# A change to a kernel

A Trainium2 kernel in raw Bass. Each change is traced through the code before it is run; then its result is given, and at the end why.

## The inputs

From the reference program:

~~~python
D_MODEL = 1024
BATCH = 1
SEQ = 256
DEPTH = 2
N_MIXERS = 2
N_RET = (DEPTH + 1) // 2
N_LRU = DEPTH // 2
RET_HEADS = D_MODEL // 256
RET_DK = 256
RET_DV = 2 * RET_DK
RET_QK_W = RET_HEADS * RET_DK
RET_V_W = RET_HEADS * RET_DV
RET_CHUNK = 128
ROPE_BASE = 10000.0
LRU_WIDTH = 1536
LRU_BLOCK = 256
LRU_BLOCKS = LRU_WIDTH // LRU_BLOCK
LRU_CONV = 4
LRU_C = 8.0
D_FF = ((8 * D_MODEL // 3 + 255) // 256) * 256
NORM_EPS = 1e-6
DEPTH_2 = 1
GRID_W = 64
CTX_LEN = 256
D_SSD = D_MODEL
SSD_HEADDIM = 64
SSD_HEADS = D_SSD // SSD_HEADDIM
SSD_GROUPS = 4
SSD_HEADS_PER_GROUP = SSD_HEADS // SSD_GROUPS
SSD_STATE = 128
CONV_W = 5
CHUNK = 128
CONV_DIM = D_SSD + 2 * SSD_GROUPS * SSD_STATE
D_FOURIER = D_MODEL // 2
FOURIER_GROUPS = 4
FOURIER_CH = D_FOURIER // FOURIER_GROUPS
D_MIX = D_SSD + D_FOURIER
D_PROJ = D_SSD + CONV_DIM + 2 * SSD_HEADS + D_FOURIER
N_EXPERT_GROUPS = 4
EXPERTS_PER_GROUP = 8
N_EXPERTS = N_EXPERT_GROUPS * EXPERTS_PER_GROUP
TOP_K_INNER = 2
def setup_inputs(seed=0):
    out = dict(first_inputs(seed))
    for name, value in second_inputs(seed + 1).items():
        if name != "x":
            out[name + "_2"] = value
    return out
def setup_inputs(seed=0):
    import zlib
    import numpy as np
    out = dict(_drawn_inputs(seed))
    spreads = {}
    factors = {'lru_gate_b': 14.461,
     'ctx_2': 4.232,
     'norm1_2': 2.885,
     'conv_b_2': 8.0,
     'd_skip_2': 200.0,
     'ssd_norm_2': 3.546,
     'b_rg_2': 21.957,
     'b_re_2': 18.345,
     'norm2_2': 3.251}
    for name, (base, spread) in spreads.items():
        noise = np.random.default_rng([zlib.crc32(name.encode()), seed]).standard_normal(out[name].shape)
        drawn = base * np.exp(spread * noise) if base else spread * noise
        out[name] = jnp.asarray(drawn.astype(out[name].dtype))
    for name, factor in factors.items():
        out[name] = (out[name] * factor).astype(out[name].dtype)
    return out
~~~

## The kernel

This version passes the check below. Parts that the changes do not touch are left out, as marked.

~~~python
from contextlib import ExitStack
import numpy as np
import concourse.bass as bass
from concourse import mybir
F32 = mybir.dt.float32
F32R = mybir.dt.float32r
I32 = mybir.dt.int32
ALU = mybir.AluOpType
ACT = mybir.ActivationFunctionType
AX_X = mybir.AxisListType.X
P = 128
T = 256
# ... lines 13 to 30 left out
NE = NG * NJ
# ... lines 32 to 35 left out
BPC = 8
CHUNK = BPC * P
SPLIT = 3
RING = 6
# ... lines 40 to 64 left out
SLOT = [u % DENSE_SLOTS for u in range(DENSE)]
TURN = [SLOT[:u].count(SLOT[u]) for u in range(DENSE)]
DENSE_USES = [SLOT.count(i) for i in range(RING)]
# ... lines 68 to 82 left out
EXPERT_UNITS = 3 * NE
BODY = 24
# ... lines 85 to 119 left out
for _m in range(KX):
    _seq.append(("ssd_xs", _m))
    _seq.append(("turn_b", _m) if _m < TURN_LAG else ("turn", _m - TURN_LAG))
for _m in range(KB // 2):
    _seq.append(("ssd_b", _m))
    _seq.append(("turn", KX - TURN_LAG + _m))
# ... lines 126 to 155 left out
def two_blocks(nc, a, out):
    ctx = ExitStack()
    with ctx:
        def sb(name, shape, dt=F32):
            x = ctx.enter_context(nc.sbuf_tensor(name, shape, dt))
            base[name] = nc.sbuf_base - 4 * int(np.prod(shape[1:]))
# ... lines 162 to 168 left out
        ring = [sb(f"ring{s}", [P, UNIT]) for s in range(RING)]
# ... lines 170 to 283 left out
        slot_full = [sem(f"slot_full{i}") for i in range(RING)]
        x_in = [sem(f"x_in{j}") for j in range(4)]
        first_in = [sem(f"first_in{j}") for j in range(4)]
        slot_used = [sem(f"slot_used{i}") for i in range(RING)]
        bank_full = [sem(f"bank_full{i}") for i in range(ROT)]
        bank_read = [sem(f"bank_read{i}") for i in range(ROT)]
        s = {n: sem(n) for n in (
            "ld_vec", "rtok_full", "rtok_ready", "g_ready", "gate_hi", "gate_lo",  "ld_glob", "ld_ret", "ld_ssd", "ld_ctx", "ld_wdt", "ld_wfour", "ld_route", "four_hi_ready", "y_hi_ready", "y_lo_ready", "dev_ready", "rtk_ready", "bias_ready",
            "ones_set", "csil_zero", "csil_ready", "w_hi_ready", "w_lo_ready", "chunk_used", "in_hi_ready", "in_lo_ready",
            "sq_ready", "osq_ready", "osum_ready", "sum_ready", "silu_ready", "hid_ready", "gy_ready", "pool_ready", "pool_step", "stats_full", "rstd_ready", "scaled_ready", "h_ready", "x_ready", "rope_done",
            "on_ready", "omv_ready", "osd_ready", "pads_zero", "uc_ready", "tap_ready", "lsp_dve", "lsp_act", "a_ready",
            "th_ready", "lsq_arg", "lsq_ready", "g_done", "go_hi_ready", "go_ready", "mod_full", "wt_ready", "ctx_sum", "ctx_full", "ctx_dev", "ctx_rstd", "ctx_v", "ctx_w", "ctx_hi_ready", "ctx_lo_ready", "coef_ready", "wdt_hi_ready", "wdt_lo_ready", "center_ready", "x_mod",
            "dt_dve", "dt_act", "dt_ready", "xw_ready", "xd_ready", "rl_ready", "cl_ready", "ce_ready", "dec_ready",
            "m_ready", "y_ready", "exp_arg", "exp_ready", "msk_ready", "count_full", "route_ready", "moe_init",
            "eq_ready", "sel_ready", "gath_full", "xg_ready", "sc_full", "sc_free", "gu_full", "gs_ready",
            "hs_ready", "ht_full", "ht_ready", "y_full", "yp_ready", "ylo_ready", "thi_ready", "gcol_ready", "out_done", "held_in", "dve_step", "act_step")}
        def bank(t):
            return ps[:, t % ROT, :]
        def await_room(pe, t):
            if t >= ROT:
                pe.wait_ge(bank_read[t % ROT], t // ROT)
        def await_full(eng, t):
            eng.wait_ge(bank_full[t % ROT], t // ROT + 1)
        def await_read(eng, t):
            eng.wait_ge(bank_read[t % ROT], t // ROT + 1)
        def chunks_by(name, j):
            first, count = CHUNK_AT[name]
            if name == "ret_v":
                return first + 4 * (j + 1) + 2
            if name == "ret_out" or name.startswith("ffn_out"):
                return min(first + -(-2 * (j + 1) * (KV if name == "ret_out" else KF) // BPC) + 2, CHUNK_AT["mix_out"][0])
            if name in OUTER and j < 4:
                return first + 10 + j // 2
            upto = first + 2 * (j + 1) + 2
            return min(upto, first + count) if name == "lru_y" else upto
        def await_unit(eng, u):
            if u:
                eng.wait_ge(slot_full[SLOT[u]], 16 * (TURN[u] + (SLOT[u] != 0)))
            else:
                for j in range(4):
                    eng.wait_ge(first_in[j], 16)
        OUTPUTS = ("ret_out", "ffn_out0", "lru_out", "ffn_out1")
        NORMS = [("ret", 0), ("x", 0), ("ffn", 0), ("x", 1), ("lru", 0), ("x", 2), ("ffn", 1), ("x", 3), ("v", 0), ("h", 0),
                 ("h", 1)]
        def await_norm(eng, n):
            kind, i = NORMS[n]
            if kind == "ffn":
                await_read(eng, TILE[f"ffn_in{i}", KF - 1])
            elif kind == "ret":
                eng.wait_ge(s["rope_done"], 2 * HEADS)
            elif kind == "lru":
                eng.wait_ge(s["pool_ready"], KL)
            elif kind == "v":
                eng.wait_ge(s["scaled_ready"], KD)
            else:
                eng.wait_ge(s["h_ready"] if kind == "h" else s["x_ready"], KD * (i + 1))
        block = ctx.enter_context(nc.Block())
        @block.sync
        def _(sp):
            sp.dma_start(vec[:, :], a["vec"]).then_inc(s["ld_vec"], 16)
            for j, piece in enumerate(("x", "w", "x", "w", "x", "x", "w", "w")):
                if piece == "x":
                    n = (0, None, 1, None, 2, 3)[j]
                    sp.dma_start(X[:, 2 * n:2 * n + 2, :], a["x"][:, 2 * n:2 * n + 2, :]).then_inc(x_in[n], 16)
                else:
                    n = (None, 0, None, 1, None, None, 2, 3)[j]
                    part = slice(n * CHUNK, (n + 1) * CHUNK)
                    sp.dma_start(ring[0][:, part], a["dense"][0][:, part]).then_inc(first_in[n], 16)
            for u in range(1, DENSE):
                if TURN[u]:
                    sp.wait_ge(slot_used[SLOT[u]], TURN[u])
                if u == DENSE - 1:
                    await_full(sp, TILE["state", SG_ - 1])
                sp.dma_start(ring[SLOT[u]][:, :], a["dense"][u]).then_inc(slot_full[SLOT[u]], 16)
            def load_expert(n, unit):
                i = EXPERT_SLOT[n]
                sp.dma_start(ring[i][:, :], a["experts"][bass.ds(unit, 1)].rearrange("u p n -> (u p) n")).then_inc(
                    slot_full[i], 16)
            def expert_rest(done):
                def turn(b, first):
                    for n in range(first, RING):
# ... lines 365 to 379 stand in the diff
                else:
                    if EXPERT_SLOT[n] == FOUR_SLOT:
                        sp.wait_ge(s["chunk_used"], MIX0 + FG)
                    sp.wait_ge(slot_used[EXPERT_SLOT[n]], DENSE_USES[EXPERT_SLOT[n]])
                load_expert(n, n)
            expert_rest(0)
            sp.wait_ge(s["route_ready"], 1)
            n_rounds = sp.value_load(rounds[0:1, 0:1], min_val=1, max_val=T // CAP)
            with sp.If(n_rounds > 1):
                with sp.Fori(1, n_rounds) as r:
                    for n in range(RING):
                        early = 1 if n == RING - 1 else 0
                        sp.wait_ge(slot_used[EXPERT_SLOT[n]], r * (EXPERT_UNITS // RING) + (DENSE_USES[EXPERT_SLOT[n]] + early))
                        load_expert(n, n)
                    expert_rest(r * (EXPERT_UNITS // RING))
            for j in range(4):
                sp.wait_ge(s["h_ready"], KD + 2 * j + 2)
                sp.dma_start(out[:, 2 * j:2 * j + 2, :], H[:, 2 * j:2 * j + 2, :]).then_inc(s["out_done"], 16)
            sp.wait_ge(s["out_done"], 64)
        @block.gpsimd
        def _(pool):
            steps = [0]
            def settle(x):
                x.then_inc(s["pool_step"], 1)
                steps[0] += 1
                pool.wait_ge(s["pool_step"], steps[0])
            def sum_squares(i):
                for j in range(1, 4):
                    pool.wait_ge(s["sq_ready"], 4 * i + j + 1)
                    settle(pool.tensor_tensor(out=sq2[:, 0:2, :], in0=sq2[:, 0:2, :], in1=sq2[:, 2 * j:2 * j + 2, :],
                                              op=ALU.add))
                pool.tensor_tensor(out=sq2[:, 0, :], in0=sq2[:, 0, :], in1=sq2[:, 1, :], op=ALU.add).then_inc(
                    s["sum_ready"], 1)
            rstd2 = rstd[:, :].unsqueeze(1).to_broadcast([P, 2, T])
            sum_squares(0)
            await_unit(pool, 2)
            pool.dma_start(cst[:, :], a["ret_cst"]).then_inc(s["ld_ret"], 16)
            pool.dma_start(iota[:, :], a["glob"][:, 0:CAP]).then_inc(s["ld_glob"], 16)
            pool.dma_start(ident[:, :], a["glob"][:, CAP:CAP + P]).then_inc(s["ld_glob"], 16)
            pool.dma_start(upper[:, :], a["glob"][:, CAP + P:CAP + 2 * P]).then_inc(s["ld_glob"], 16)
            pool.dma_start(wdt[:, :, :], a["wdt"]).then_inc(s["ld_wdt"], 16)
            sum_squares(1)
            pool.dma_start(cx, a["ctx"]).then_inc(s["ld_ctx"], 16)
            sum_squares(2)
            pool.wait_ge(s["rstd_ready"], 5)
            for j in range(KL):
                await_read(pool, TILE["lru_u", j] if j < KL // 2 else TILE["lru_y", j - KL // 2])
                v = upad[:, 2 * j:2 * j + 2, LPAD:] if j < KL // 2 else gy[:, 2 * j - KL:2 * j - KL + 2, :]
                pool.tensor_tensor(out=v, in0=v, in1=rstd2, op=ALU.mult).then_inc(s["pool_ready"], 1)
            sum_squares(3)
            pool.wait_ge(s["ld_ctx"], 16)
            settle(pool.tensor_tensor(out=sqc, in0=cx, in1=cx, op=ALU.mult))
            settle(pool.tensor_tensor(out=sqc[:, 0:4, :], in0=sqc[:, 0:4, :], in1=sqc[:, 4:8, :], op=ALU.add))
            settle(pool.tensor_tensor(out=sqc[:, 0:2, :], in0=sqc[:, 0:2, :], in1=sqc[:, 2:4, :], op=ALU.add))
            pool.tensor_tensor(out=sqc[:, 0, :], in0=sqc[:, 0, :], in1=sqc[:, 1, :], op=ALU.add).then_inc(s["ctx_sum"], 1)
            pool.wait_ge(s["ctx_rstd"], 1)
            for j in range(4):
                c2 = cx[:, 2 * j:2 * j + 2, :]
                pool.tensor_tensor(out=c2, in0=c2, in1=lnb.unsqueeze(1).to_broadcast([P, 2, T]), op=ALU.mult).then_inc(s["ctx_v"], 1)
            for j in range(4):
                pool.wait_ge(s["ctx_hi_ready"], 2 * j + 2)
                pool.tensor_tensor(out=ctx_lo[:, 2 * j:2 * j + 2, :], in0=cx[:, 2 * j:2 * j + 2, :],
                                   in1=ctx_hi[:, 2 * j:2 * j + 2, :].bitcast(F32), op=ALU.subtract).then_inc(s["ctx_lo_ready"], 1)
            sum_squares(4)
            pool.wait_ge(s["mod_full"], 12)
            pool.dma_start(wr[0], a["wroute"][:, 0:4, :]).then_inc(s["ld_route"], 16)
            pool.dma_start(wfour, a["wfour"].rearrange("p (a b) n -> p a (b n)", a=2)).then_inc(s["ld_wfour"], 16)
            await_full(pool, TILE["ssd_xs", KX - 1])
            pool.dma_start(cst[:, 0:2048], a["ssd_cst"]).then_inc(s["ld_ssd"], 16)
            pool.dma_start(wr[1], a["wroute"][:, 4:8, :]).then_inc(s["ld_route"], 16)
            await_full(pool, TILE["ssd_z", 3])
            for h in range(SH):
                await_read(pool, TILE["row", h])
                if h >= 4:
                    await_full(pool, TILE["y", h // 2 - 2])
                cg = c_lat[:, h // 4:h // 4 + 1, :].to_broadcast([P, 2, T])
                pool.tensor_tensor(out=cut(ce_at[h % 4], 2, T), in0=cut(act2[:, h % 2, :], 2, T), in1=cg, op=ALU.mult).then_inc(
                    s["ce_ready"], 1)
            for j in (1, 2):
                pool.wait_ge(s["sq_ready"], 4 * 6 + j + 1)
# ... lines 460 to 462 left out
        def _(pe):
# ... lines 464 to 745 left out
            def turn(m):
                pe.wait_ge(s["wt_ready"], KB // 2 + m + 1)
                t = TILE["turn", m]
                await_room(pe, t)
                x = xs_both(m)
                turned(t, [x[:, n, tau * P:(tau + 1) * P] for n in range(2) for tau in range(2)])
# ... lines 752 to 760 left out
            for m in range(KX):
# ... lines 762 to 766 left out
                else:
                    turn(m - TURN_LAG)
            for j in range(KB // 2):
                split_gemm("ssd_b", 2 * j + 2, KD, in_hi, in_lo, first_m=2 * j, unit=lambda name, i: release("ssd_xs", 1))
                turn(KX - TURN_LAG + j)
# ... lines 772 to 781 left out
            def dft_tokens(g):
# ... lines 783 to 785 left out
                for n, (tau, part, tab) in enumerate(((0, 0, clx), (1, 0, clx), (0, 1, slx), (1, 1, slx))):
                    lo = tau * 256 + part * P
# ... lines 788 to 849 left out
            for kind, i in head_order():
# ... lines 851 to 865 left out
                else:
# ... lines 867 to 874 left out
                    for part in range(6):
                        for h in (2 * i, 2 * i + 1):
# ... lines 877 to 879 left out
                            x, cols, y = (
# ... lines 881 to 885 left out
                                (state_of[:, 256 + lo:256 + lo + SP_], slice(0, T), ce_at[h % 4][:, T:2 * T]))[part]
                            mm(bank(t)[rows, cols], x, y, part == 0, part == 5,
                               bank_full[t % ROT] if part == 5 and h % 2 else None)
# ... lines 889 to 910 left out
                    y_sums(3)
                n = MIX0 + b // BPC
                if b % BPC == 0:
                    chunk_begin(n)
                wh, wl = (w[:, b % BPC * P:(b % BPC + 1) * P] for w in (part_hi(n), part_lo(n)))
                if c >= KX:
                    xh, xl = four_hi[:, c - KX, :], four_lo[:, c - KX, :]
                    await_read(pe, TILE["dft", 3 * (c - KX) + 2])
                else:
                    xh, xl = y_hi[:, c, :], y_lo[:, c, :]
                    pe.wait_ge(s["y_lo_ready"], c + 1)
                last = c == KX - 1 and m % 2 == 1
                o = bank(t)[:, m % 2 * T:(m % 2 + 1) * T]
                mm(o, wh, xh, c == KX and m % 2 == 0, False)
                mm(o, wh, xl, False, False)
                mm(o, wl, xh, False, last, bank_full[t % ROT] if last else None)
                if last and m > 1:
                    logits(m // 2 - 1)
            chunk_end()
            left.append(slot_used[SLOT[DENSE - 1]])
            logits(3)
            pe.wait_ge(s["sum_ready"], 6)
            pe.wait_ge(s["sq_ready"], 4 * 7)
            for tau in range(2):
                for n, c in enumerate((0, KD - 2, KD - 1)):
                    mm(ps[:, STAT, T + tau:T + tau + 1], SQ[:, c, tau * P:(tau + 1) * P], ones[:, 0:1], n == 0, n == 2,
                       s["rtok_full"] if tau == 1 and n == 2 else None)
            for half in range(2):
                for tau in range(2):
                    tt = TILE["t_tok", 2 * half + tau]
                    await_room(pe, tt)
                    turned(tt, [X[:, 4 * half + c, tau * P:(tau + 1) * P] for c in range(4)])
            t = TILE["route", 1]
            await_room(pe, t)
            pe.wait_ge(s["msk_ready"], 1)
            mm(bank(t)[:, 0:NE], upper[:, :], msk[:, 0, :], True, True)
            mm(bank(t)[:, NE:2 * NE], ones[:, :], msk[:, 0, :], True, False)
            mm(bank(t)[:, NE:2 * NE], upper[:, :], msk[:, 1, :], False, True, bank_full[t % ROT])
            pe.wait_ge(s["dev_ready"], 1)
            mm(ps[:, STAT, T:T + NE], ones[:, :], msk[:, 0, :], True, False)
            mm(ps[:, STAT, T:T + NE], ones[:, :], msk[:, 1, :], False, True, s["count_full"])
            def held_rows(i):
                if i < 5:
                    return cst[:, i * FE:(i + 1) * FE]
                return act2[:, i - 5, :] if i < 7 else lr2[:, :, :].rearrange("p a b -> p (a b)")
            def keep_busy(bk, n):
                for _ in range(2 * n):
                    pe.matmul(ps[:, bk, 0:P], ones[:, :], ones[:, :], start=True, stop=True)
            def scatter(use0, n0, par, end=False):
                for part in range(4):
                    if end and part % 2 == 0:
                        pe.wait_ge(s["ylo_ready"], n_rounds * NE + part // 2)
                        pe.wait_ge(s["yp_ready"], n_rounds * NE + part // 2)
                    if end and part > 1:
                        pe.wait_ge(s["x_ready"], KD * 4 + 2 * (part - 1))
                    else:
                        pe.wait_ge(s["sc_free"], use0 + (n0 + max(part, 1) + 1))
                    for m in range(2):
                        c = 2 * part + m
                        o = ps[:, 6 + (n0 + part) % 2, m * T:(m + 1) * T]
                        mm(o, yp_hi[:, c * P:(c + 1) * P], SGt[:, par, :], True, False)
                        i = mm(o, yp_lo[:, c * P:(c + 1) * P], SGt[:, par, :], False, True)
                    i.then_inc(s["sc_full"], 1)
            def gather(tp, half, first):
                for c in range(4 * half, 4 * half + 4):
                    o = ps[:, first + c % 4 // 2, c % 2 * T:(c % 2 + 1) * T]
                    for tau in range(2):
                        for n, x in enumerate((t_hi, t_lo)):
                            i = mm(o, x[:, tau, c * P:(c + 1) * P], S2[:, tp, tau, :], tau + n == 0, tau + n == 2)
                    if c % 2:
                        i.then_inc(s["gath_full"], 1)
            await_read(pe, TILE["route", 0])
            await_read(pe, TILE["route", 1])
            for half in range(2):
                for tau in range(2):
                    await_read(pe, TILE["t_tok", 2 * half + tau])
                if half == 0:
                    pe.wait_ge(s["eq_ready"], 1)
                gather(0, half, GATHER0[half])
            pe.wait_ge(s["route_ready"], 1)
# ... lines 991 to 1005 stand in the diff
                        release_half(5)
                        for up in range(2):
                            if up:
                                pe.wait_ge(s["yp_ready"], pair * 2 + 1)
# ... lines 1010 to 1016 stand in the diff
                                    w = await_half(2 * up + c // 4)
                                    if c:
                                        release_half(2 * up)
                                if par == 0 and up == 0:
                                    pe.wait_ge(s["xg_ready"], turns * 16 + (8 * tp + c + 1))
                                for e in range(2):
                                    lo = par * P + e * CAP
                                    mm(ps[e * CAP:(e + 1) * CAP, up, :], xg[:, tp, c, lo:lo + CAP],
                                       held_rows(4 * e + c) if held else
                                       w[:, (4 * e + c % 4) * FE:(4 * e + c % 4 + 1) * FE], c == 0, c == KD - 1,
                                       s["gu_full"] if e == 1 and c == KD - 1 else None)
                            release_half(2 * up + 1)
                        pe.wait_ge(s["sc_free"], turns * 20 + (5 * n + 5))
                        for tau in range(2):
                            i = pe.transpose(ps[:, 6 + (5 * n + 4) % 2, tau * P:(tau + 1) * P],
                                             SGb[:, tp, tau, par * P:(par + 1) * P], ident[:, :])
                        i.then_inc(s["sc_full"], 1)
                        pe.wait_ge(s["sel_ready"], turns * 2 + (tp + 2))
                        gather(1 - tp, par, 2)
                        pe.wait_ge(s["hs_ready"], pair + 1)
                        for c in range(KE):
                            i = pe.transpose(ps[:, 0, c * P:(c + 1) * P], hs[:, c * P:(c + 1) * P], ident[:, :])
                        i.then_inc(s["ht_full"], 1)
                        pe.wait_ge(s["ht_ready"], pair + 1)
                        for c in range(KE):
                            if c % 2 == 0:
                                w = await_half(4 + c // 2)
                                if c:
                                    release_half(4)
                            for half in range(2):
                                for e in range(2):
                                    lo = (2 * e + c % 2) * D + half * 512
# ... lines 1049 to 1057 stand in the diff
            norm_sums(squares_of_input(7), 0)
        @block.scalar
        def _(act):
            steps = [0]
            def fn(o, i, f, inc=None, **kw):
                x = act.activation(o, i, f, **kw)
                if inc is not None:
                    x.then_inc(inc, 1)
                return x
            def settle(x):
                x.then_inc(s["act_step"], 1)
                steps[0] += 1
                act.wait_ge(s["act_step"], steps[0])
            def read(t, o, f=ACT.Copy, cols=512, **kw):
                await_full(act, t)
                fn(o, bank(t)[:, 0:cols], f, bank_read[t % ROT], **kw)
            def pairs(v, j):
                return v[:, 2 * j:2 * j + 2, :].rearrange("p a b -> p (a b)")
            def squares(src, ready):
                for j in range(4):
                    ready(j)
                    fn(pairs(SQ, j), pairs(src, j), ACT.Square, s["sq_ready"])
            def inv_rms(n, bk=STAT):
                act.wait_ge(s["stats_full"], n + 1)
                if n:
                    await_norm(act, n - 1)
                settle(fn(lnb[:, :], ps[:, bk, 0:T], ACT.Ln, scale=1.0 / D, bias=col("eps")))
                fn(rstd[:, :], lnb[:, :], ACT.Exp, s["rstd_ready"], scale=-0.5)
            def mixer_last(name):
                t = TILE[name, 3]
                fn(pairs(M, 3), bank(t), ACT.Copy, bank_read[t % ROT])
            def next_input(i, name, units):
                first = CHUNK_AT[name][0]
                if i:
                    inv_rms(2 * i - 1)
                    mixer_last(OUTPUTS[i - 1])
                for j in range(4):
                    for c in (2 * j, 2 * j + 1):
                        if i:
                            act.wait_ge(s["x_ready"], KD * (i - 1) + c + 1)
                        else:
                            act.wait_ge(x_in[j], 16)
                        fn(in_hi[:, c, :], X[:, c, :], ACT.Identity, s["in_hi_ready"], scale=col("norm_g", 2 * i * KD + c))
                        if i == 0 and c == 2 * j and j < 3:
                            weights_hi(j + 1)
                    fn(pairs(sq2, j), pairs(X, j), ACT.Square, s["sq_ready"])
                    if i:
                        weights_hi(first + j + 3)
                for u in units:
                    mod_read(u)
                weights_hi(first + KD)
                inv_rms(2 * i)
            def mod_read(i):
                if i >= 2:
                    act.wait_ge(s["mod_full"], i - 1)
                read(TILE["mod", i], act2[:, i % 2, :])
            def mixer_out(name, before=None):
                for j in range(4):
                    t = TILE[name, j]
                    if before is not None:
                        before(j)
                    if j == 3:
                        fn(small[:, 500:501], col("eps"), ACT.Ln)
                    await_full(act, t)
                    fn(pairs(SQ, j), bank(t), ACT.Square, s["osq_ready"])
                    if j < 3:
                        fn(pairs(M, j), bank(t), ACT.Copy, bank_read[t % ROT])
            def x_after(i):
                return lambda j: act.wait_ge(s["x_ready"], KD * i + 2 * j + 2)
            chunk = [0]
            def weights_hi(upto):
                for n in range(chunk[0], upto):
                    u, lo = CHUNK_UNIT[n]
                    if u:
                        await_unit(act, u)
                    else:
                        act.wait_ge(first_in[n], 16)
                    if n >= SPLIT:
                        act.wait_ge(s["chunk_used"], set_free(n))
                    if n == MIX0:
# ... lines 1138 to 1172 left out
            def gate_hi(h):
                for tau in range(2):
                    await_read(act, TILE[f"t{h}", tau])
                    part = slice(tau * P, (tau + 1) * P)
                    fn(sg_hi[:, 4 * h:4 * h + 4, part], sg[:, 4 * h:4 * h + 4, part], ACT.Copy, s["gate_hi"])
# ... lines 1178 to 1302 left out
            def center_two(name, v, j, first):
                center(TILE[name, j], [v[:, 2 * j + n, :] for n in range(2)], [first + 2 * j + n for n in range(2)])
# ... lines 1305 to 1311 left out
            def turned_tile(m):
                t = TILE["turn", m]
# ... lines 1314 to 1474 left out
            def gathered(tp, half, first, count):
                for n in range(2):
                    act.wait_ge(s["gath_full"], count + (n + 1))
                    for m in range(2):
                        c = 4 * half + 2 * n + m
                        fn(xg[:, tp, c, :], ps[:, first + n, m * T:(m + 1) * T], ACT.Identity, s["xg_ready"],
# ... lines 1481 to 1485 left out
            with act.Fori(0, n_rounds) as r:
                with act.Fori(0, EXPERT_UNITS // BODY) as b:
                    turns = r * (EXPERT_UNITS // BODY) + b
                    for n in range(4):
                        pair, tp, par = turns * 4 + n, n // 2, n % 2
# ... lines 1491 to 1494 left out
                        gathered(1 - tp, par, 2, turns * 8 + (2 * n + 4))
# ... lines 1496 to 1503 left out
        def _(dve):
# ... lines 1505 to 1568 left out
            def next_input(i, name):
                first = CHUNK_AT[name][0]
# ... lines 1571 to 1576 left out
                for j in range(4):
# ... lines 1578 to 1586 left out
                    if j:
                        weights_lo(first + (0, 3, 5, KD)[j])
# ... lines 1589 to 1677 left out
            def modulation():
                settle(modulated(0, 5 * KD))
                for n, (part, which, gain) in enumerate(((4, 0, "norm2"), (1, 0, "norm1"), (1, 1, "norm1"))):
                    stt(coef[:, 2 - n, :], mod[:, part * KD:(part + 1) * KD, which], 1.0, col(gain, 0, KD), ADD, MUL,
# ... lines 1682 to 1710 left out
            first, count = CHUNK_AT["lru_u"][0], CHUNK_AT["lru_u"][1] + CHUNK_AT["lru_y"][1]
            for i in range(KL):
                weights_lo(first + min(count, 10 + (5 * i + 4) // 4))
# ... lines 1714 to 1779 left out
            def taps_two(name, v, j, first):
# ... lines 1781 to 1783 left out
                taps(t, [v[:, 2 * j + n, :] for n in range(2)], [bank(t)[:, n * T:(n + 1) * T] for n in range(2)],
                     [first + 2 * j + n for n in range(2)])
# ... lines 1786 to 1855 left out
            for m in range(KX):
                await_read(dve, TILE["turn", m])
# ... lines 1858 to 1994 left out
            def token_rest(j):
# ... lines 1996 to 1998 left out
                part = slice(half * 512, (half + 1) * 512)
                stt(t_lo[:, tau, part], bank(t), rstd_tok[:, tau:tau + 1], t_hi[:, tau, part].bitcast(F32), MUL, SUB,
# ... lines 2001 to 2014 left out
            def scatter_add(use0, n0, end=False):
                for part in range(4):
                    dve.wait_ge(s["sc_full"], use0 + (n0 + part + 1))
                    for m in range(2):
                        c = 2 * part + m
                        stt(X[:, c, :], ps[:, 6 + (n0 + part) % 2, m * T:(m + 1) * T], mod[:, 5 * KD + c, 0:1], X[:, c, :], MUL,
                            ADD, s["x_ready"] if end else s["sc_free"] if m else None)
# ... lines 2022 to 2066 left out
            with dve.Fori(0, n_rounds) as r:
                with dve.Fori(0, EXPERT_UNITS // BODY) as b:
                    turns = r * (EXPERT_UNITS // BODY) + b
                    for n in range(4):
                        pair, tp, par = turns * 4 + n, n // 2, n % 2
                        if par == 0:
                            select(b * 16 + 8 * tp + 8, 1 - tp, turns * 2 + (tp + 2))
                        scatter_add(turns * 20, 5 * n)
# ... lines 2075 to 2077 left out
                        dve.wait_ge(s["sc_full"], turns * 20 + (5 * n + 5))
# ... lines 2079 to 2081 left out
                        for half in range(2):
                            part = slice(half * 512, (half + 1) * 512)
                            dve.wait_ge(s["yp_ready"], pair * 2 + (2 + half))
                            stt(yp_lo[:, part], ps[:, 4 + half, :], gcol[:, par, :], yp_hi[:, part].bitcast(F32), MUL, SUB,
# ... lines 2086 to 2092 left out
def _units(x):
    n = -(-x.shape[1] // UNIT)
    if n * UNIT != x.shape[1]:
        x = np.concatenate([x, np.zeros((P, n * UNIT - x.shape[1]), x.dtype)], 1)
    return x.reshape(P, n, UNIT).transpose(1, 0, 2)
def _blocks(w, tiles=None):
    kt, mt = w.shape[0] // P, w.shape[1] // P
# ... lines 2100 to 2103 left out
def _outer_blocks(w, tiles=None):
    kt, mt = w.shape[0] // P, w.shape[1] // P
# ... lines 2106 to 2108 left out
    first = x[:, :BPC].transpose(0, 2, 1, 3)
    return _units(np.concatenate([first.reshape(P, -1), x[:, BPC:].reshape(P, -1)], 1))
def _mix_blocks(w):
    kt, mt = w.shape[0] // P, w.shape[1] // P
# ... lines 2113 to 2115 left out
def _third_blocks(w):
    kt, mt = w.shape[0] // P, w.shape[1] // P
    x = w.reshape(kt, P, mt, P).transpose(1, 0, 2, 3)
    return _units(np.concatenate([x[:, :8].reshape(P, -1), x[:, 8:].transpose(0, 2, 1, 3).reshape(P, -1)], 1))
def _rows(w):
    return w.reshape(-1, P, w.shape[1]).transpose(1, 0, 2)
def _cols(x):
    return np.moveaxis(x.reshape(*x.shape[:-1], -1, P), -1, 0).reshape(P, -1)
# ... lines 2124 to 2152 left out
def _layout(i):
# ... lines 2154 to 2182 left out
    dense = np.concatenate([parts[name][first:first + n] for name, first, n in STREAM])
    experts = []
    for e in range(0, NE, 2):
        for name in ("w_eg_2", "w_eu_2", "w_ed_2"):
            halves = [_rows(one[name][0, x]).reshape(P, 2, -1) for x in (e, e + 1)]
            experts.append(_units(np.stack(halves, 2).reshape(P, -1)))
# ... lines 2189 to 2216 left out
    return {
        "vec": vec, "x": _rows(one["x"][0].T), "ctx": _rows(one["ctx_2"][0].T), "dense": dense,
        "experts": np.concatenate(experts), "ret_cst": ret, "ssd_cst": ssd, "glob": glob,
        "wdt": _rows(wi[:, t0:f0]), "wfour": one["w_four_2"][0].transpose(1, 0, 2), "wroute": _rows(wroute),
    }
def kernel(**inputs):
# ... lines 2223 to 2226 left out
    dram = {n[3:]: nc.dram_tensor(n, x.shape, F32, kind="ExternalInput").ap() for n, x in arrays.items()}
# ... lines 2228 to 2231 left out
~~~

## The check

Each version is built for the chip and then run in the instruction-level simulator with its race detector on. The run must end, and the outputs must be finite and agree with the reference within bounds. A version can fail by a data race, a semaphore race, a deadlock, NaN or inf, wrong values, a read of memory that it has not written, or a refusal by the build. The simulator fills memory that was never written with NaN and refuses most reads of bytes that still belong to an earlier tile. The race detector takes semaphore waits and drains, with what follows from them, as order. Queue order serves between TensorE's matmuls and transposes, except in the row-tile case below; on another engine it does not order a compute instruction's write after an earlier compute instruction's read, whatever the distance. It also counts as data races, when nothing orders them, two engines on one PSUM bank and 32-partition quadrant, reads included; two matmuls from different row tiles of one tiling mode into one bank and quadrant; and two Pool instructions in which different Q7 cores both read or both write the same 16 partitions, the cores being counted from each operand's start partition. A wait on an engine's compute instruction covers its earlier compute instructions. Most reads of SBUF or PSUM bytes last written under another tensor's name are refused, padding included.

## Change 1, to the kernel above

~~~diff
--- before.py
+++ after.py
@@ -365,15 +365,15 @@
                         early = 2 if n == RING - 1 else 1
                         sp.wait_ge(slot_used[EXPERT_SLOT[n]], b + done + (DENSE_USES[EXPERT_SLOT[n]] + early))
                         load_expert(n, b * RING + n + RING)
-                with sp.Fori(0, EXPERT_UNITS // RING - 2) as b:
+                turn(0, 1)
+                with sp.Fori(1, EXPERT_UNITS // RING - 1) as b:
                     turn(b, 0)
-                turn(EXPERT_UNITS // RING - 2, 1)
             for n in range(RING):
                 if EXPERT_SLOT[n] == PART_SLOT:
                     sp.wait_ge(s["h_ready"], KD)
                     first = 0
                     for x in (flat_cst, act2[:, :, :].rearrange("p a b -> p (a b)"), lr2[:, :, :].rearrange("p a b -> p (a b)")):
-                        part = a["experts"][EXPERT_UNITS - RING][:, first:first + x.shape[1]]
+                        part = a["experts"][RING][:, first:first + x.shape[1]]
                         sp.dma_start(x, part).then_inc(s["held_in"], 16)
                         first += x.shape[1]
                     sp.wait_ge(s["chunk_used"], CHUNKS)
@@ -991,15 +991,13 @@
             pe.wait_ge(s["moe_init"], 1)
             n_rounds = pe.value_load(rounds[0:1, 0:1], min_val=1, max_val=T // CAP)
             with pe.Fori(0, n_rounds) as r:
-                def four_pairs(b, end):
+                def four_pairs(b, begin):
                     turns = r * (EXPERT_UNITS // BODY) + b
                     for n in range(4):
                         pair, tp, par = turns * 4 + n, n // 2, n % 2
                         def await_half(j):
                             i = EXPERT_SLOT[j]
-                            of_round = EXPERT_UNITS // RING - (j == 0)
-                            pe.wait_ge(slot_full[i], r * (16 * of_round) + b * (16 * BODY // RING)
-                                       + 16 * (DENSE_USES[i] - (i == 0) + n + 1))
+                            pe.wait_ge(slot_full[i], turns * (16 * BODY // RING) + 16 * (DENSE_USES[i] - (i == 0) + n + 1))
                             return ring[i]
                         def release_half(j):
                             left.append(slot_used[EXPERT_SLOT[j]])
@@ -1010,7 +1008,7 @@
                                 pe.wait_ge(s["ylo_ready"], pair * 2 + 1)
                                 scatter(turns * 20, 5 * n, 1 - par)
                             for c in range(KD):
-                                held = end and n == 3 and not up and c < 4
+                                held = begin and n == 1 and not up and c < 4
                                 if held and c == 0:
                                     pe.wait_ge(s["held_in"], 48)
                                 elif c % 4 == 0:
@@ -1049,9 +1047,9 @@
                                     mm(ps[e * CAP:(e + 1) * CAP, 4 + half, :], hT[:, c, e * CAP:(e + 1) * CAP],
                                        w[:, lo:lo + 512], c == 0, c == KE - 1,
                                        s["y_full"] if e == 1 and c == KE - 1 and half == 1 else None)
-                with pe.Fori(0, EXPERT_UNITS // BODY - 1) as b:
+                four_pairs(0, True)
+                with pe.Fori(1, EXPERT_UNITS // BODY) as b:
                     four_pairs(b, False)
-                four_pairs(EXPERT_UNITS // BODY - 1, True)
             keep_busy(1, 3)
             scatter(n_rounds * (5 * NE // 2), 0, 1, True)
             keep_busy(1, 3)
~~~

### Trace

1. The diff, hunk by hunk.
 - Sync, `expert_rest`: the peeled trip moves from last, `turn(14, 1)`, to first, `turn(0, 1)`. The loop runs over b = 1..14. The buffers are the ring slots, the semaphores `slot_used` and `slot_full`.
 - Sync, held part: `a["experts"][EXPERT_UNITS - RING]` becomes `a["experts"][RING]`. The destinations `flat_cst`, `act2`, `lr2` and the semaphore `held_in` stay.
 - PE, `four_pairs(b, begin)` and `await_half`: the term `of_round`, with its `- (j == 0)`, goes. The threshold on `slot_full[i]` becomes `turns * (16 * BODY // RING) + 16 * (DENSE_USES[i] - (i == 0) + n + 1)`.
 - PE, `held`: from `end and n == 3` to `begin and n == 1`.
 - PE, loops: `four_pairs(0, True)` first, then `Fori(1, EXPERT_UNITS // BODY)` with False.

2. Numbers. The printed `N_EXPERTS` is 32 and `NE = NG * NJ` is taken as that; `EXPERT_UNITS` = 96, `RING` = 6, `BODY` = 24. So there are 16 pairs per round, six units per pair, and four bodies of four pairs. `16 * BODY // RING` = 64. `held_rows` takes 5 rows from `cst`, 2 from `act2` and 1 from `lr2`, eight rows of `FE`, which is one unit's eight row blocks `(4 * e + c % 4) * FE`.

3. Which units does the sync engine load? The preload calls `load_expert(n, n)` for n = 0..5, which is pair 0. `turn(0, 1)` loads units b*6 + n + 6 = 7..11, pair 1 without unit 6. The loop over b = 1..14 loads 12..17 up to 90..95, pairs 2 to 15 complete. Unit 6 is the one now in the held buffers, and index `RING` = 6 agrees. PE reads the held rows at body 0, n = 1, `not up`, c < 4, which is pair 1, half 0. Data and reader match.

4. Is the held data ordered before its earlier reader? PE does `pe.wait_ge(s["held_in"], 48)` at c == 0, and three DMAs give 16 each, so 48 means that all three have landed. The Trainium skill's DMA page says that only the full count shows landed data; 48 is the full total. The loads sit in the preload loop before `expert_rest(0)`, behind `h_ready`, as they were. In later rounds `held_in` stays at 48 and the contents are those of unit 6. Nothing depends on pair 1 having run, so this wait can be met. The writers of those buffers in the omitted parts cannot be checked.

5. Does the reuse of the slot of half 0 stay safe? The wait is `slot_used[EXPERT_SLOT[n]] >= b + done + (DENSE_USES + early)`, with early = 1 for n = 0. PE calls `release_half(2 * up)` when c = 4 whether or not the pair is held, so pair 0 brings the slot to D+1 and pair 1 to D+2 (D = `DENSE_USES` of that slot). `turn(1, 0)`, n = 0, waits for 1 + D + 1 = D+2, the release by pair 1. That is later than strictly needed, since pair 1 did not read the slot, but it is safe and can be met: pair 1 does not wait on `slot_full` for half 0. The last trip, b = 14, waits for D+15, the release by pair 14. The round loop waits for r*16 + D, all 16 releases. These counts hold.

6. For n = 5, early = 2: `release_half(5)` at the head of each pair adds one release before the first pair's own, so `turn(0, 1)` waits for D+2 on that slot, given at the head of pair 1. Pair 1 needs unit 11 only at c = 2 of its down matmuls, after that release is attached to a matmul. No cycle here.

7. Do the `slot_full` thresholds for halves 1 to 5 agree? Let F = DENSE_USES[i] - (i == 0), the dense loads counted on `slot_full`. Pair 0 waits 16(F+1), from the preload. Pair 1 waits 16(F+2), from `turn(0, 1)`. Body 1, n = 0 waits 64 + 16(F+1) = 16(F+5), the fifth load, pair 4. Body 3, n = 3 waits 192 + 16(F+4) = 16(F+16). Sixteen loads per round make this right, and `turns * 64` carries it over rounds.

8. Now half 0, whose slot gets only 15 loads per round. Its loads are units 0, 12, 18, 24, ..., 90. After the preload `slot_full` is 16(F+1). `turn(0, 1)` begins at n = 1 and adds nothing. `turn(1, 0)` loads unit 12 and brings it to 16(F+2).
 PE, pair 0: waits 16(F+1), met. Pair 1: `held`, no wait at c = 0; at c = 4 it awaits half 1 and releases half 0. Pair 2 (body 0, n = 2, `held` False): at c = 0 `await_half(0)` waits for 0 + 16(F + 2 + 1) = 16(F+3). Available is 16(F+2).

9. Can another increment reach 16(F+3)? The next load into that slot is `turn(2, 0)`, n = 0, unit 18. It waits for `slot_used` >= 2 + D + 1 = D+3. PE has given D+2 so far (pairs 0 and 1). The third release comes from `release_half(0)` in pair 2 at c = 4, which stands after the c = 0 wait in PE's own stream. So PE waits for a load which waits for PE. The held DMAs increment `held_in`, not `slot_full`. `load_expert` increments `slot_full[i]` only once per unit, and all dense loads are already in F. There is no escape.

10. Did the old version have the same gap? There the missing load was pair 15's, after every other half-0 wait of the round; pair 14 waited for 16(F+15), the fifteenth load. The `of_round` of 15 for j == 0 corrected only later rounds. Moving the gap to pair 1 shifts every half-0 wait from pair 2 on by one load, and the new formula subtracts nothing for it.

11. Remaining places: `turn(0, 1)` with a Python 0 and `done` of 0 or an expression is ordinary arithmetic. `w` is assigned at c == 4 of pair 1 before use there. Shapes of the held slice are unchanged.

12. Weighing. The held data, the reuse of slots and the other five halves trace clean up to pair 2. The half-0 wait of pair 2 in the first round asks for one load more than can arrive, on every schedule and independent of routing. The forecast is a hang with PE on `slot_full` and sync on `slot_used`; no earlier race or wrong read shows in the printed lines.

Verdict before the run: it deadlocks (chance of passing: 2 in 100).

### Result

The version deadlocked.

~~~text
DeadlockException: Deadlock detected!
simulate(): machine quiescent with 8 timeline(s) still parked — deadlock:
  Core 0: PE waits for SP, SP waits for PE.
  The program has branches, so an instruction said to be still to come may never run.
  Core 0: PE is stuck at I-9026 (RegisterAlu, just before kernel.py:472): slot_full4 (Sem104) is 288 and must be >= 304. SP I-293 (DMACopy, kernel.py:360) adds 16 on each pass of its loop, and SP is stuck in that loop at I-13876; 2 more instructions would add to it.
  Core 0: SP is stuck at I-13876 (FusedRegOps, just before kernel.py:360): slot_used5 (Sem119) is 2 and must be >= 3. PE I-8756 (Matmult, kernel.py:472) adds 1 on each pass of its loop, and PE is stuck in that loop at I-9026; 7 more instructions would add to it.
  Core 0: ACT is stuck at I-11658 (Activation, kernel.py:1061): gu_full (Sem227) is 4 and must be >= 5. PE I-8793 (Matmult, kernel.py:472) adds 1 on each pass of its loop, and PE is stuck in that loop at I-9026; 15 more instructions would add to it.
  Core 0: PL is stuck at I-13868 (EventSemaphore, just after kernel.py:461): barrier_Pool_Activation_PE_DVE_SP_gather (Sem96) is 0 and must be >= 4. SP I-13865 (Drain, just after kernel.py:397) would add 1, but comes 53 instructions after I-13876, where SP is stuck; 3 more instructions would add to it.
  Core 0: DVE is stuck at I-13731 (TensorScalarPtr, kernel.py:1519): sc_full (Sem225) is 10 and m
~~~

## Trying a fix

Steps 8 and 9 found it: `slot_full4` is 288 and pair 2 wants 304, one load of 16 more. SP stops earlier than step 9 says: `slot_used5`, 2 against 3, is likely `turn(1, 0)`, n = 5, wanting pair 2's head release. The text is cut at DVE.

~~~diff
--- before.py
+++ after.py
@@ -998,5 +998,8 @@
                         def await_half(j):
                             i = EXPERT_SLOT[j]
-                            pe.wait_ge(slot_full[i], turns * (16 * BODY // RING) + 16 * (DENSE_USES[i] - (i == 0) + n + 1))
+                            of_round = EXPERT_UNITS // RING - (j == 0)
+                            skipped = 1 if j == 0 and not (begin and n == 0) else 0
+                            pe.wait_ge(slot_full[i], r * (16 * of_round) + b * (16 * BODY // RING)
+                                       + 16 * (DENSE_USES[i] - (i == 0) + n + 1 - skipped))
                             return ring[i]
                         def release_half(j):
~~~

Pair 2 now waits for 288, which unit 12 supplies; its first matmul can then give the head release that SP awaits. Pair 15 asks for the fifteenth load, and each later round adds 15 for half 0, 16 for the rest. Each next load still waits for the preceding reader's release, so no new semaphore race is expected. The remaining risk is a fault after pair 2 in left-out lines, judged small. Chance of passing: 93 in 100.

The patched version passed the check.

The pass confirms that pair 2 gets past its wait and that the counts hold in the rounds the run took. The patch cures the fault: it changes only the threshold, adds no order and keeps the early held pair. That SP was parked at `turn(1, 0)`, n = 5, rests on the left-out slot table, and the pass does not prove it. The patched version was not run on a chip.

## Why change 1 failed

The rule comes from the code: a wait must not ask for more increments than can precede it. Before the change the half-0 wait also counted one load per pair within a round, and that was safe because only pair 15, last in its round, had none; `of_round` carried the 15 loads on. A chip would hang too: the Trainium skill's page on hangs names unsatisfiable semaphore waits as a cause.

The trace in hindsight. The forecast was right. Step 8 decided it and holds, and step 10 correctly explained why the old placement of the gap was safe. Step 9 names the `slot_used` wait before unit 18; the message shows SP parked earlier in the same blocked chain, on `slot_used5`, whose third release also lies behind PE's wait. The patched version, which keeps the held unit and the slot-reuse waits of steps 3 to 6, passed with them. Steps 2 and 4 rested partly on left-out lines: `NG * NJ` and the earlier users of the held buffers.

To carry over. When a load in a counted ring is skipped, or the skip moves to another trip, recount the cumulative waits on that slot for every trip and round. Include the releases that are still pending behind the wait.
